# A change to a kernel

A Trainium2 kernel in raw Bass for eight cores. Each change is traced through the code before it is run; then its result is given, and at the end why.

## The inputs

From the reference program:

~~~python
D_MODEL = 1024
BATCH = 1
SEQ = 1024
DEPTH = 1
CHUNK = 64
MIX_WIDTH = D_MODEL
HG_HEADS = 4
HG_DK = 128
HG_DV = 128
HG_WIDTH = HG_HEADS * HG_DV
SW_HEADS = 8
SW_KV_HEADS = 2
SW_GROUP = SW_HEADS // SW_KV_HEADS
SW_HEAD_DIM = 64
SW_WIDTH = SW_HEADS * SW_HEAD_DIM
SW_WINDOW = 128
SW_WIN_CHUNKS = SW_WINDOW // CHUNK
IN_SIZES = (HG_HEADS * HG_DK, HG_HEADS * HG_DK, HG_WIDTH, HG_WIDTH,
            SW_WIDTH, SW_KV_HEADS * SW_HEAD_DIM, SW_KV_HEADS * SW_HEAD_DIM)
IN_OFFS = tuple(int(v) for v in np.cumsum((0,) + IN_SIZES))
IN_COLS = IN_OFFS[-1]
PEER_HEADS = 8
PEER_NKEYS = 128
PEER_NEXP = PEER_NKEYS * PEER_NKEYS
PEER_DKEY = 256
PEER_HALF = PEER_DKEY // 2
PEER_TOPK = 16
PEER_BLOCK = 128
RMS_EPS = 1e-6
kernel_name = "hymba_hgrn2_swa_peer_block"
_drawn_inputs = setup_inputs
def setup_inputs(seed: int = 0) -> dict:
    key = jax.random.key(seed)
    ks = jax.random.split(key, 13)
    f32 = jnp.float32
    nrm = lambda k, shp, sc: jax.random.normal(k, shp, f32) * sc
    return {
        "x": nrm(ks[0], (BATCH, SEQ, D_MODEL), 1.0),
        "norm1_g": 1.0 + nrm(ks[1], (DEPTH, D_MODEL), 0.02),
        "w_in": nrm(ks[2], (DEPTH, D_MODEL, IN_COLS), D_MODEL ** -0.5),
        "hg_lb_logits": nrm(ks[3], (DEPTH + 1, HG_HEADS * HG_DK), 1.0),
        "hg_norm_g": 1.0 + nrm(ks[4], (DEPTH, HG_WIDTH), 0.02),
        "sw_sinks": nrm(ks[5], (DEPTH, SW_HEADS), 0.5),
        "w_out": nrm(ks[6], (DEPTH, MIX_WIDTH, D_MODEL), MIX_WIDTH ** -0.5),
        "norm2_g": 1.0 + nrm(ks[7], (DEPTH, D_MODEL), 0.02),
        "peer_wq": nrm(ks[8], (DEPTH, D_MODEL, PEER_HEADS * PEER_DKEY), D_MODEL ** -0.5),
        "peer_subkeys": nrm(ks[9], (DEPTH, PEER_HEADS, 2, PEER_NKEYS, PEER_HALF), PEER_HALF ** -0.5),
        "peer_u": nrm(ks[10], (DEPTH, PEER_NEXP, D_MODEL), D_MODEL ** -0.5),
        "peer_v": nrm(ks[11], (DEPTH, PEER_NEXP, D_MODEL), PEER_HEADS ** -0.5),
        "final_norm_g": 1.0 + nrm(ks[12], (D_MODEL,), 0.02),
    }
def setup_inputs(seed=0):
    import zlib
    import numpy as np
    out = dict(_drawn_inputs(seed))
    spreads = {}
    factors = {'hg_norm_g': 9.397, 'sw_sinks': 24.164, 'final_norm_g': 24.101, 'norm2_g': 11.208}
    for name, (base, spread) in spreads.items():
        noise = np.random.default_rng([zlib.crc32(name.encode()), seed]).standard_normal(out[name].shape)
        drawn = base * np.exp(spread * noise) if base else spread * noise
        out[name] = __import__('jax').numpy.asarray(drawn.astype(out[name].dtype))
    for name, factor in factors.items():
        out[name] = (out[name] * factor).astype(out[name].dtype)
    return out
~~~

## The kernel

This version passes the check below. Parts that the changes do not touch are left out, as marked.

~~~python
from contextlib import ExitStack
import numpy as np
import concourse.bass as bass
from concourse import mybir
P = 128
F32 = mybir.dt.float32
U32 = mybir.dt.uint32
ALU = mybir.AluOpType
ACT = mybir.ActivationFunctionType
AX_X = mybir.AxisListType.X
NCORES = 8
D = 1024
SEQ = 1024
DC = D // P
HC = DC // 2
HG = 4
HW = HG * P
SW_HEADS, SW_KV, HD, T = 8, 2, 64, 64
GROUP = SW_HEADS // SW_KV
KV = 2 * SW_KV * HD
LEVELS = 6
PH, NKEYS, TOPK = 8, 128, 16
NHK = PH * TOPK
UNITS = PH // 2
EPS = 1e-6
LOG_FLOOR = 1e-18
ARG_CAP = 80.0
LN_SCALE = 2.0 ** -52
ROOT_START = float(0x5f3759df)
NEG = -3.0e38
SCRATCH = 4096
RING = 7
DIAGS = 8
ORDER = [3, 2, 1, 0, 7, 6, 5, 4]
XBUF = [0, 1, 1, 0, 1, 0, 2, 1]
BLOCKS = len(ORDER)
BATCHES = [slice(0, 1), slice(1, 2), slice(2, 4), slice(4, 8)]
QUARTER = [0, 1, 2, 3, 2, 3, 0, 1]
SMALL = 2 * DC + HG + GROUP + TOPK
PARTS = {"q": (0, HW), "z": (HW, HW), "i": (2 * HW, HW), "gate": (3 * HW, HW),
         "swq": (4 * HW, SW_HEADS * HD), "swkv": (4 * HW + SW_HEADS * HD, KV)}
def batch_of(column):
    return next(n for n, cols in enumerate(BATCHES) if column < cols.stop)
def is_own(n):
    return n % 4 == 0
def shape_constants():
# ... lines 47 to 57 left out
        to = u[:, None]
# ... lines 59 to 75 left out
    iota = np.tile(np.arange(TOPK, dtype=np.float32), (P, 1))
    shared = {"c_tables": np.concatenate([ident, pair, later], 1), "c_iota": iota,
              "c_levels": np.concatenate([sums.reshape(T, -1), level.reshape(T, -1)], 1)}
    return shared, np.stack([first, alibi]), np.stack([alibi, alibi])
class Steps:
    def __init__(self, eng, sem):
        self.eng, self.sem, self.n = eng, sem, 0
    def mark(self, ins):
        self.n += 1
        ins.then_inc(self.sem, 1)
        return self.n
    def until(self, n):
        self.eng.wait_ge(self.sem, n)
    def step(self, ins):
        self.until(self.mark(ins))
def row(ap, width):
    return ap.rearrange("(o n) -> o n", o=1).broadcast_to([P, width])
def inverse_root(nc, s, r, x, tmp):
    if r.shape[1] == 1:
        s.step(nc.vector.scalar_tensor_tensor(tmp, r, r, x, ALU.mult, ALU.mult))
    else:
        s.step(nc.vector.tensor_tensor(tmp, r, r, ALU.mult))
        s.step(nc.vector.tensor_tensor(tmp, tmp, x, ALU.mult))
    s.step(nc.vector.tensor_scalar(tmp, tmp, -0.5, 1.5, ALU.mult, ALU.add))
    s.step(nc.vector.tensor_tensor(r, r, tmp, ALU.mult))
def own_inverse_root(nc, s, r, x, tmp):
    bits, start = tmp.bitcast(U32), r.bitcast(U32)
    s.step(nc.vector.tensor_scalar(bits, x.bitcast(U32), 1, None, ALU.logical_shift_right))
    s.step(nc.vector.tensor_scalar(start, bits, -1.0, ROOT_START, ALU.mult, ALU.add))
    for _ in range(3):
        inverse_root(nc, s, r, x, tmp)
def build(nc, a):
    with ExitStack() as ctx:
        def sb(name, shape, dt=F32):
            return ctx.enter_context(nc.sbuf_tensor(name, shape, dt))
        def sem(name):
            return ctx.enter_context(nc.semaphore(name))
        ps = ctx.enter_context(nc.psum_tensor("ps", [P, 8, 512], F32))
# ... lines 114 to 117 left out
        tiny, unit, undo = sb("tiny", [P, 1]), sb("unit", [P, 1]), sb("undo", [P, 1])
        esink = sb("esink", [P, GROUP])
        stat, own_root = sb("stat", [P, 4, BLOCKS]), sb("own_root", [P, 2])
        lb2 = sb("lb2", [P, 2, HW])
        wzi = sb("wzi", [P, 2, DC, HW])
        pool_mem = sb("pool", [P, 3 * DC * HW + DC * KV])
        wout = sb("wout", [P, DC, D])
        wq_a_mem = sb("wq_a", [P, DC * HW])
        x_mem = sb("xblk", [P, 3 * DC * P + SMALL])
        x2 = [x_mem[:, n * DC * P:(n + 1) * DC * P].rearrange("p (c t) -> p c t", c=DC) for n in (2, 0, 1)]
        x_first, small = x_mem[:, 2 * DC * P:], x_mem[:, 3 * DC * P:]
        g1c, g2c, hgnc, sink, iota = (small[:, at:at + n] for at, n in ((0, DC), (DC, DC), (2 * DC, HG), (2 * DC + HG, GROUP), (2 * DC + HG + GROUP, TOPK)))
        ez, rz, ff, ffo, acc, kk, vp, vo, kd, kdo = (sb(n, [P, HW]) for n in ("ez", "rz", "ff", "ffo", "acc", "kk", "vp", "vo", "kd", "kdo"))
        dec, pick = sb("dec", [P, LEVELS + 1, T]), sb("pick", [P, LEVELS + 1, T])
        ke = pick[:, 0:LEVELS]
        attn = sb("attn", [P, HG, T])
        qT, kT, qb = sb("qT", [P, HG, T]), sb("kT", [P, HG, T]), sb("qb", [P, HG, T])
        state, btot = sb("state", [P, HG, P]), sb("btot", [P, HG])
        swq, kvn = sb("swq", [P, 2 * P]), sb("kvn", [P, 2, P])
        swT = sb("swT", [P, 4, P])
# ... lines 138 to 160 left out
        chunk = DC * HW
        def streamed(at, width):
            return pool_mem[:, at:at + DC * width].rearrange("p (c n) -> p c n", c=DC)
        w_q, w_gate, w_swq, w_swkv = streamed(0, HW), streamed(2 * chunk, HW), streamed(chunk, HW), streamed(3 * chunk, KV)
# ... lines 165 to 169 left out
        x_own = [x2[0], wq_a_mem[:, 0:DC * P].rearrange("p (c t) -> p c t", c=DC)]
        raw_parts = h2_a[:, 0:HW]
        natural = [wout[:, k, :] for k in range(BLOCKS)]
        pT = swT
# ... lines 174 to 179 left out
        def bank(n, k=1, parts=None):
            v = ps[:, n:n + k, :].rearrange("p a b -> p (a b)")
            return v if parts is None else v.rearrange("p (h t) -> p h t", h=parts)
        B_I, B_SUF, B_KDV, B_Q, B_S = 1, 2, 3, 6, 7
        B_PART, B_SWKV, B_QT, B_KT, B_TR, B_SC, B_PT, B_OT = (4, 6), (5, 1), (6, 5), (7, 5), (7, 2), (4, 2), (7, 3), (5, 3)
        B_D, B_LS, B_O, B_ON, B_Y, B_XT, B_H2, B_ACC = (6, 5), (4, 5), (7, 5), (6, 1), (5, 0), (4, 1), (2, 2), (4, 5)
        B_END, B_LB, B_DUP, B_BT = 0, 6, (5, 6), 6
        OWN = slice(T, P)
        def z_bank(n):
            return bank({1: 4, 6: B_Q}.get(n, 0))
        L = {n: sem(n) for n in ("x4_in wz0_in wz1_in wz2_in wz3_in wi0_in wi1_in wi2_in wi3_in lb_in q0_in q1_in gate0_in gate1_in swq_in swkv_in tables_in alibi_in "
                                 "wout_in xs_in gf_in out_sem").split()}
        x_in = [sem(f"x_in{n}") for n in range(BLOCKS)]
        nat_in = [sem(f"nat_in{n}") for n in range(BLOCKS)]
        wq_in, sk_in = ([sem(f"{name}{n}") for n in range(PH)] for name in ("wq_in", "sk_in"))
        uv_in = [sem(f"uv_in{n}") for n in range(RING)]
        S = {n: sem(n) for n in ("tab lbsm lbps lb xe dup dup_sb raw lexp ss ms rs ready xg xp z cap ex f logf suf esuf acc kd i vp stp part qg e_silu x_silu silu "
                                 "swkv kv_sb QT qT KT kT TR swT SC s p pn PT pT OT mixsw Dp E QK hs at kdv state bt bt_sb "
                                 "O osq oms ors on ON mixhg y x1 xsq xpr xms xrs xroot XT hT q_ps qn qT_ps qnT s_ps ss_sb "
                                 "H2 h2 sx gx rows gates dot diag vd fin").split()}
        act_steps, dve_steps = sem("act_steps"), sem("dve_steps")
        block = ctx.enter_context(nc.Block())
        @block.sync
        def _(sp):
            def load(to, src, done):
                sp.dma_start(to, src).then_inc(done, 16)
            def own_half_in(to, part, half):
                cs = slice(half * HC, (half + 1) * HC)
                load(to[:, cs], a["w_" + part][:, cs], L[f"{part}{half}_in"])
            def projection_in(k, part):
                for n in range(DC // 2):
                    cs = slice(2 * n, 2 * n + 2)
                    load(wzi[:, k, cs], a["w_" + part][:, cs], L[f"w{part}{n}_in"])
            def x_block(n):
                load(x2[XBUF[n]], a["xT"][ORDER[n]], x_in[n])
            def squares_input(k):
                load(natural[k], a["x"][ORDER[k]], nat_in[k])
            def queries_in(unit):
                load(wq_of[unit], a["w_query"][QUARTER[unit]], wq_in[unit])
            def keys_in(unit):
                load(skT[:, unit % 2], a["subkeysT"][:, 4 * QUARTER[unit]:4 * QUARTER[unit] + 4], sk_in[unit])
            load(x_first, a["x_first"], x_in[0])
            load(lb2[0:1].rearrange("p k n -> p (k n)"), a["hg_lb_logits"], L["lb_in"])
            projection_in(0, "z")
            squares_input(0)
            x_block(1)
            projection_in(1, "i")
            squares_input(1)
            load(tables[:].rearrange("p n t -> p (n t)"), a["c_tables"], L["tables_in"])
            load(levels[T:].rearrange("p n t -> p (n t)"), a["c_levels"], L["tables_in"])
            for half in range(2):
                own_half_in(w_q, "q", half)
                own_half_in(w_gate, "gate", half)
            load(x_own[1], a["xT"][ORDER[4]], L["x4_in"])
            load(w_swq, a["w_swq"], L["swq_in"])
            load(w_swkv, a["w_swkv"], L["swkv_in"])
# ... lines 236 to 240 left out
            load(st[:], a["alibi"][0], L["alibi_in"])
            sp.wait_ge(S["swkv"], 1)
            x_block(3)
            load(xs[0], a["x_own"][0], L["xs_in"])
# ... lines 245 to 247 left out
            keys_in(1)
            sp.wait_ge(S["part"], 2)
            for unit in range(3):
                queries_in(unit)
# ... lines 252 to 282 left out
        def _(pool):
            def scale_x(n):
                pool.wait_ge(x_in[n], 16)
                x = x2[XBUF[n]]
                nc.gpsimd.tensor_tensor(x, x, g1c.unsqueeze(2).broadcast_to([P, DC, P]), ALU.mult).then_inc(S["xp"], 1)
            def gather(s):
                if s >= RING:
                    pool.wait_ge(S["vd"], s - RING + 1)
                elif s == 0:
                    pool.wait_ge(S["q_ps"], 1)
                elif s == 2:
                    pool.wait_ge(S["q_ps"], 2)
                elif s == 4:
                    pool.wait_ge(S["swkv"], 2)
                at = lead_row[:] if s == 0 else rows[:, s // TOPK, s % TOPK:s % TOPK + 1]
                pool.indirect_dma_start(rings[s % RING], None, a["peer_uv"],
                                        bass.IndirectOffsetOnAxis(ap=at, axis=0)).then_inc(uv_in[s % RING], 16)
            pool.wait_ge(x_in[0], 16)
            scale_x(1)
            pool.wait_ge(L["x4_in"], 16)
            nc.gpsimd.tensor_tensor(x_own[1], x_own[1], g1c.unsqueeze(2).broadcast_to([P, DC, P]), ALU.mult).then_inc(S["xe"], 1)
            for n in range(2, 7):
                scale_x(n)
            for s in range(NHK):
                if s == 0:
                    pool.wait_ge(S["rows"], 1)
                elif s == 1:
                    pool.wait_ge(S["rows"], 2)
                elif s == TOPK // 2:
                    pool.wait_ge(S["rows"], 3)
                elif s % TOPK == 0:
                    pool.wait_ge(S["rows"], s // TOPK + 3)
                gather(s)
                if s == 18:
                    scale_x(7)
        @block.vector
        def _(dve):
            s = Steps(dve, dve_steps)
            v = nc.vector
            lb, neg_omlb = lb2[:, 0, :], lb2[:, 1, :]
            def scale_x(n):
                dve.wait_ge(x_in[n], 16)
                for half in range(2):
                    cs = slice(half * HC, (half + 1) * HC)
                    x = x2[XBUF[n]][:, cs]
                    v.tensor_tensor(x, x, g1c[:, cs].unsqueeze(2).broadcast_to([P, HC, P]), ALU.mult).then_inc(S["xg"], 1)
            def inverse_norms(b):
                cols = BATCHES[b]
                dve.wait_ge(S["ss"], cols.stop)
                s.step(v.tensor_scalar(stat[:, 1, cols], stat[:, 0, cols], 1.0 / D, EPS, ALU.mult, ALU.add))
                dve.sem_inc(S["ms"], 1)
                dve.wait_ge(S["rs"], b + 1)
                inverse_root(nc, s, stat[:, 2, cols], stat[:, 1, cols], stat[:, 3, cols])
                dve.sem_inc(S["ready"], 1)
            def cap(n):
                dve.wait_ge(S["z"], n + 1)
                v.tensor_scalar(ez[:], z_bank(n), stat[:, 2, n:n + 1], ARG_CAP, ALU.mult, ALU.min).then_inc(S["cap"], 1)
            def keys_and_forget(n):
                dve.wait_ge(S["ex"], n + 1)
                if n > 0 and is_own(n - 1):
                    dve.wait_ge(S["logf"], n)
                    dve.wait_ge(S["KT"], n // 4 + 1)
                elif n % 4 > 1:
                    dve.wait_ge(S["acc"], 2 * (n // 4) + n % 4 - 1)
# ... lines 347 to 352 left out
            def decayed_keys(n):
                dve.wait_ge(S["esuf"], n + 1)
                to = kdo if is_own(n) else kd
                v.tensor_tensor(to[:], to[:], kk[:], ALU.mult).then_inc(S["kd"], 1)
            def add_to_later(n):
                dve.wait_ge(S["logf"], n + 1)
                if n % 4 == 1:
                    v.tensor_tensor(acc[0:T], ff[0:T], ffo[0:T], ALU.add)
                    v.tensor_copy(acc[T:], ff[T:]).then_inc(S["acc"], 1)
                else:
                    dve.wait_ge(S["suf"], n + 1)
                    v.tensor_tensor(acc[:], acc[:], ff[:], ALU.add).then_inc(S["acc"], 1)
            def cap_silu(g):
                dve.wait_ge(S["qg"], g + 1)
                v.tensor_scalar(e_silu, qg[:], -ARG_CAP, -1.0, ALU.max, ALU.mult).then_inc(S["e_silu"], 1)
            def silu(g):
                dve.wait_ge(S["x_silu"], g + 1)
                s.step(v.scalar_tensor_tensor(e_silu, e_silu, 1.0, r_silu, ALU.add, ALU.mult))
                s.step(v.scalar_tensor_tensor(e_silu, e_silu, 2.0, r_silu, ALU.subtract, ALU.mult))
                v.scalar_tensor_tensor(qg[:], e_silu, -1.0, qg[:], ALU.mult, ALU.mult).then_inc(S["silu"], 1)
            def window_scores(g):
                dve.wait_ge(L["alibi_in"], 16 * (g + 1))
                dve.wait_ge(S["SC"], g + 1)
                scores = ps[:, B_SC[g]:B_SC[g] + 2, 0:2 * P].rearrange("p a (i t) -> p a i t", i=2)
                st4 = st[:].rearrange("p (a i) t -> p a i t", a=2)
# ... lines 378 to 382 left out
            def window_probs(g):
                dve.wait_ge(S["p"], g + 1)
                s.step(v.reduce_sum(ssum[:, 0, :], st[:], AX_X))
                s.step(v.tensor_tensor(ssum[:, 0, :], ssum[:, 0, :], esink[:], ALU.add))
                s.step(v.reciprocal(ssum[:, 1, :], ssum[:, 0, :]))
                v.tensor_tensor(st[:], st[:], ssum[:, 1, :].unsqueeze(2).broadcast_to([P, GROUP, P]), ALU.mult).then_inc(S["pn"], 1)
            def decayed(g, h):
                n = HG * g + h
                dve.wait_ge(S["E"], n + 1)
                if h == 0:
                    dve.wait_ge(S["qT"], g + 1)
                    dve.wait_ge(S["kT"], g + 1)
                if n > 0:
                    dve.wait_ge(S["at"], n)
                v.tensor_tensor(qb[:, h], qT[:, h], dec[:, LEVELS], ALU.mult)
                if g == 0:
                    v.tensor_copy(btot[:, h:h + 1], dec[:, LEVELS, T - 1:T])
                v.tensor_tensor(ke, dec[:, 0:LEVELS], kT[:, h].unsqueeze(1).broadcast_to([P, LEVELS, T]), ALU.mult)
                v.tensor_tensor(dec[:, 0:LEVELS], dec[:, 0:LEVELS], qT[:, h].unsqueeze(1).broadcast_to([P, LEVELS, T]), ALU.mult).then_inc(S["QK"], 1)
            def weights(g, h):
                n = HG * g + h
                dve.wait_ge(S["hs"], n + 1)
                scores = ps[OWN, B_LS[g], 0:(LEVELS + 1) * T].rearrange("p (n t) -> p n t", n=LEVELS + 1)
                s.step(v.tensor_tensor(pick[OWN], scores, level[OWN], ALU.mult))
                v.reduce_sum(attn[OWN, h, :], pick[OWN].rearrange("p n t -> p t n"), AX_X).then_inc(S["at"], 1)
# ... lines 408 to 418 left out
                v.tensor_tensor(st[OWN], st[OWN], ostat[OWN, 1, :].unsqueeze(2).broadcast_to([T, HG, P]), ALU.mult).then_inc(S["on"], 1)
            def mixed(g):
                dve.wait_ge(S["ON"], g + 1)
                v.tensor_tensor(mix_hg[:], bank(B_ON[g])[:, 0:HG * T].rearrange("p (h t) -> p h t", h=HG),
                                hgnc.unsqueeze(2).broadcast_to([P, HG, T]), ALU.mult).then_inc(S["mixhg"], 1)
            def first_x(g):
                dve.wait_ge(S["y"], g + 1)
                dve.wait_ge(L["xs_in"], 16 * (g + 1))
                v.tensor_tensor(xs[g], xs[g], bank(B_Y[g]), ALU.add).then_inc(S["x1"], 1)
# ... lines 428 to 457 left out
            def finish(g):
                inverse_norm(2 + g, B_END)
                if g == 0:
                    dve.wait_ge(L["gf_in"], 16)
                v.scalar_tensor_tensor(xs[g], bank(B_ACC[g]), xstat[:, 1, 2 + g:3 + g], gf, ALU.mult, ALU.mult).then_inc(S["fin"], 1)
            def first8(pair_of):
                return [s.mark(v.max(vals[:, 0:8], src)) for src, vals, _ in pair_of][-1]
            def drop8(pair_of, width):
                for n, (src, vals, idx) in enumerate(pair_of):
                    v.max_index(idx[:, 0:8], vals[:, 0:8], src)
                    done = s.mark(v.match_replace(rest[:, n, 0:width], vals[:, 0:8], src, NEG))
                s.until(done)
            def next8(pair_of, width):
                s.until([s.mark(v.max(vals[:, 8:16], rest[:, n, 0:width])) for n, (_, vals, _) in enumerate(pair_of)][-1])
            def find8(pair_of, width):
                s.until([s.mark(v.max_index(idx[:, 8:16], vals[:, 8:16], rest[:, n, 0:width]))
                         for n, (_, vals, idx) in enumerate(pair_of)][-1])
            def against_best(k):
                s.step(v.tensor_tensor(gates[:, k, :], best[:], best[:, 0:1].broadcast_to([P, TOPK]), ALU.subtract))
                dve.sem_inc(S["sx"], 1)
# ... lines 478 to 555 left out
            def slot(n):
                g = n // (NHK // 2)
                dve.wait_ge(uv_in[n % RING], 16 * (n // RING) + 16)
                if n % (NHK // 2) == 0:
                    dve.wait_ge(S["h2"], 2 * (g + 1))
                v.scalar_tensor_tensor(u[n % RING], u[n % RING], 1.0, h2[g], ALU.mult, ALU.mult,
                                       accum_out=dots[:, n:n + 1]).then_inc(S["dot"], 1)
            def chosen(k, lo, hi):
                for step in range(lo, hi):
                    choose(k, step)
            def slots(lo, hi):
                for n in range(lo, hi):
                    slot(n)
# ... lines 569 to 616 left out
            v.tensor_copy(state[:], bank(B_KDV, 1, HG)).then_inc(S["state"], 1)
# ... lines 618 to 760 left out
            def squares(k):
                act.wait_ge(nat_in[k], 16)
                f(natural[k], natural[k], ACT.Square, accum_out=stat[:, 0, k:k + 1]).then_inc(S["ss"], 1)
            def root(b):
                cols = BATCHES[b]
                act.wait_ge(S["ms"], b + 1)
                s.step(f(stat[:, 2, cols], stat[:, 1, cols], ACT.Ln))
                f(stat[:, 2, cols], stat[:, 2, cols], ACT.Exp, scale=-0.5).then_inc(S["rs"], 1)
            def exps(n):
                act.wait_ge(S["cap"], n + 1)
                s.step(f(ez[:], ez[:], ACT.Exp))
                s.step(f(rz[:], ez[:], ACT.Ln, bias=unit[:], scale=LN_SCALE))
                f(rz[:], rz[:], ACT.Exp, bias=undo[:], scale=-1.0).then_inc(S["ex"], 1)
            def log_forget(n):
                act.wait_ge(S["f"], n + 1)
                if is_own(n) and n > 0:
                    act.wait_ge(S["Dp"], HG)
                f((ffo if is_own(n) else ff)[:], ff[:], ACT.Ln, bias=tiny[:]).then_inc(S["logf"], 1)
            def decay_suffix(n):
                act.wait_ge(S["suf"], n + 1)
                if n % 4 > 1:
                    act.wait_ge(S["stp"], n)
                elif n == 4:
                    act.wait_ge(S["kdv"], 1)
                f((kdo if is_own(n) else kd)[:], bank(B_SUF), ACT.Exp).then_inc(S["esuf"], 1)
            def values(n):
                act.wait_ge(S["i"], n + 1)
                if n % 4 > 1:
                    act.wait_ge(S["stp"], n)
                elif n == 4:
                    act.wait_ge(S["kdv"], 1)
                act.wait_ge(S["ready"], batch_of(n) + 1)
                f((vo if is_own(n) else vp)[:], bank(B_I), ACT.Copy, scale=stat[:, 2, n:n + 1]).then_inc(S["vp"], 1)
            def own_roots(g):
                act.wait_ge(S["dup"], g + 1)
                copy(own_root[:, g:g + 1], bank(B_DUP[g])[:, 0:1]).then_inc(S["dup_sb"], 1)
            def second_parts():
                act.wait_ge(S["part"], 2)
                copy(raw_parts, bank(B_PART[1])).then_inc(S["raw"], 1)
            def lower_bounds():
                act.wait_ge(S["lbps"], 1)
                for k in range(2):
                    done = copy(lb2[:, k], bank(B_LB + k))
                done.then_inc(S["lb"], 1)
            def part_scaled(g):
                act.wait_ge(S["part"], g + 1)
                act.wait_ge(S["dup_sb"], g + 1)
                if g > 0:
                    act.wait_ge(S["on"], g)
                    act.wait_ge(S["raw"], 1)
                f(qg[:], raw_parts if g > 0 else bank(B_PART[g]), ACT.Copy, scale=own_root[:, g:g + 1]).then_inc(S["qg"], 1)
            def exps_silu(g):
                act.wait_ge(S["e_silu"], g + 1)
                s.step(f(e_silu, e_silu, ACT.Exp))
                s.step(f(r_silu, e_silu, ACT.Ln, bias=unit[:], scale=LN_SCALE))
                f(r_silu, r_silu, ACT.Exp, bias=undo[:], scale=-1.0).then_inc(S["x_silu"], 1)
            def window_scaled(g):
                act.wait_ge(S["swkv"], g + 1)
                act.wait_ge(S["dup_sb"], g + 1)
                if g > 0:
                    act.wait_ge(S["y"], g)
                to = bank(B_SWKV[g])
                f(swq[:], to[:, 0:KV], ACT.Copy, scale=own_root[:, g:g + 1])
                f(kvn[:].rearrange("p n d -> p (n d)"), to[:, KV:2 * KV], ACT.Copy, scale=stat[:, 2, 4 * g:4 * g + 1]).then_inc(S["kv_sb"], 1)
            def queries_turned(g):
                act.wait_ge(S["QT"], g + 1)
                copy(qT[:], bank(B_QT[g])[:, 0:HG * T].rearrange("p (h t) -> p h t", h=HG)).then_inc(S["qT"], 1)
            def keys_turned(g):
                act.wait_ge(S["KT"], g + 1)
                copy(kT[:], bank(B_KT[g])[:, 0:HG * T].rearrange("p (h t) -> p h t", h=HG)).then_inc(S["kT"], 1)
            def window_turned(g):
                act.wait_ge(S["TR"], g + 1)
                act.wait_ge(S["silu"], g + 1)
                copy(swT[:], bank(B_TR[g], 1, 4)).then_inc(S["swT"], 1)
            def window_exps(g):
                act.wait_ge(S["s"], g + 1)
                f(esink[:], esink[:], ACT.Exp)
                f(st[:], st[:], ACT.Exp).then_inc(S["p"], 1)
            def probs_turned(g):
                act.wait_ge(S["PT"], g + 1)
                copy(pT[:], bank(B_PT[g], 1, GROUP)).then_inc(S["pT"], 1)
            def window_mixed(g):
                act.wait_ge(S["OT"], g + 1)
                if g > 0:
                    act.wait_ge(S["y"], g)
                copy(mix_sw, bank(B_OT[g])[:, 0:HG * T].rearrange("p (h t) -> p h t", h=HG)).then_inc(S["mixsw"], 1)
            def level_decays(g, h):
                n = HG * g + h
                act.wait_ge(S["Dp"], n + 1)
                if n > 0:
                    act.wait_ge(S["hs"], n)
                f(dec[:].rearrange("p n t -> p (n t)"), bank(B_D[g])[:, 0:(LEVELS + 1) * T], ACT.Exp).then_inc(S["E"], 1)
            def output_squares(g):
                act.wait_ge(S["O"], g + 1)
                for h in range(HG):
                    f(st[OWN, h], bank(B_O[g], 1, HG)[OWN, h, :], ACT.Square, accum_out=ostat[OWN, 0, h:h + 1]).then_inc(S["osq"], 1)
            def output_root():
                act.wait_ge(S["oms"], 1)
                s.step(f(ostat[OWN, 1, :], ostat[OWN, 0, :], ACT.Ln))
                f(ostat[OWN, 1, :], ostat[OWN, 1, :], ACT.Exp, scale=-0.5).then_inc(S["ors"], 1)
            def x_squares(k):
                if k < 2:
                    act.wait_ge(S["x1"], k + 1)
                else:
                    act.wait_ge(S["vd"], NHK // 2 * (k - 1))
                junk = raw_parts if k == 0 else st[:].rearrange("p i t -> p (i t)")
                f(junk, xs[k] if k < 2 else bank(B_ACC[k - 2]), ACT.Square, accum_out=sumsq[:, k:k + 1]).then_inc(S["xsq"], 1)
            def x_root(k):
                act.wait_ge(S["xms"], k + 1)
                s.step(f(xstat[:, 1, k:k + 1], xstat[:, 0, k:k + 1], ACT.Ln))
                f(xstat[:, 1, k:k + 1], xstat[:, 1, k:k + 1], ACT.Exp, scale=-0.5).then_inc(S["xrs"], 1)
            def peer_queries(k):
                act.wait_ge(S["q_ps"], k + 1)
                if k > 0:
                    act.wait_ge(S["qT_ps"], k)
                copy(qn[:].rearrange("p n d -> p (n d)"), bank(B_Q)[:, 0:2 * P]).then_inc(S["qn"], 1)
            def peer_turned(k):
                act.wait_ge(S["qT_ps"], k + 1)
                if k > 0:
                    act.wait_ge(S["s_ps"], k)
                copy(qnT[:].rearrange("p n d -> p (n d)"), bank(B_Q)[:, 2 * P:4 * P]).then_inc(S["qnT"], 1)
            def peer_scores(k):
                act.wait_ge(S["s_ps"], k + 1)
                act.wait_ge(S["xroot"], k // UNITS + 1)
                if k > 1:
                    act.wait_ge(S["sx"], k - 1)
                f(ss[:, k % 2].rearrange("p n d -> p (n d)"), bank(B_S)[:, 0:2 * P], ACT.Copy,
                  scale=xstat[:, 1, k // UNITS:k // UNITS + 1]).then_inc(S["ss_sb"], 1)
            def normed_rows(g):
                act.wait_ge(S["H2"], g + 1)
                act.wait_ge(S["xroot"], g + 1)
                for half in range(2):
                    f(h2[g][:, half * HW:(half + 1) * HW], bank(B_H2[g] + half), ACT.Copy, scale=xstat[:, 1, g:g + 1]).then_inc(S["h2"], 1)
            def gate_exps(k):
                act.wait_ge(S["sx"], k + 1)
                f(gates[:, k, :], gates[:, k, :], ACT.Exp).then_inc(S["gx"], 1)
# ... lines 897 to 906 left out
            def second_half_out(g):
                act.wait_ge(S["fin"], g + 1)
                act.dma_start(a["out"][g * T:(g + 1) * T, HW:D], xs[g][T:, :]).then_inc(L["out_sem"], 16)
            def exps_and_logs():
                nc.scalar.preload_act_table_set("natural_log_exp_and_others")
            def slots(lo, hi):
                for n in range(lo, hi):
                    slot(n)
            def total_decays():
                act.wait_ge(S["bt"], 1)
                act.wait_ge(S["state"], 2)
                f(btot[:], bank(B_BT)[:, 0:HG], ACT.Exp).then_inc(S["bt_sb"], 1)
# ... lines 919 to 1076 left out
            slots(105, NHK)
            exps_and_logs()
            x_squares(3)
            x_root(3)
            second_half_out(1)
        @block.tensor
        def _(pe):
            mm, tr = nc.tensor.matmul, nc.tensor.transpose
            def x_ready(n):
                if n == 0:
                    pe.wait_ge(S["xg"], 2)
                else:
                    pe.wait_ge(S["xp"], n)
            def forgets(n, lo=0, hi=DC):
                if lo == 0:
                    x_ready(n)
                    if n == 6:
                        pe.wait_ge(S["qnT"], 3)
                    elif n > 1:
                        pe.wait_ge(S["cap"], min(n, 6))
                for c in range(lo, hi):
                    if n == 0 and c % 2 == 0:
                        pe.wait_ge(L[f"wz{c // 2}_in"], 16)
                    done = mm(z_bank(n), x2[XBUF[n]][:, c, :], wzi[:, 0, c, :], start=(c == 0), stop=(c == DC - 1))
                if hi == DC:
                    done.then_inc(S["z"], 1)
            def values(n, lo=0, hi=DC):
                if lo == 0:
                    if n > 0:
                        pe.wait_ge(S["vp"], n)
                    if n == 4:
                        pe.wait_ge(S["kv_sb"], 2)
                for c in range(lo, hi):
                    if n == 0 and c % 2 == 0:
                        pe.wait_ge(L[f"wi{c // 2}_in"], 16)
                    done = mm(bank(B_I), x2[XBUF[n]][:, c, :], wzi[:, 1, c, :], start=(c == 0), stop=(c == DC - 1))
                if hi == DC:
                    done.then_inc(S["i"], 1)
            def suffix(n):
                pe.wait_ge(S["logf"], n + 1)
                if n % 4 > 0:
                    pe.wait_ge(S["esuf"], n)
                if is_own(n):
                    if n > 0:
                        pe.wait_ge(S["s"], 2)
                    for half in range(2):
                        hs = slice(half * T, (half + 1) * T)
                        done = mm(bank(B_SUF)[hs], later[hs, hs], ffo[hs], start=True, stop=True)
                else:
                    mm(bank(B_SUF), later[:], ff[:], start=True, stop=False)
                    if n % 4 == 1:
                        done = mm(bank(B_SUF), ones[0:T, :], ffo[0:T, :], start=False, stop=True)
                    else:
                        pe.wait_ge(S["acc"], 2 * (n // 4) + n % 4 - 1)
                        done = mm(bank(B_SUF), ones[:], acc[:], start=False, stop=True)
                done.then_inc(S["suf"], 1)
            def state_step(n):
                pe.wait_ge(S["kd"], n + 1)
                pe.wait_ge(S["vp"], n + 1)
                if n == 4:
                    pe.wait_ge(S["state"], 2)
                    pe.wait_ge(S["mixsw"], 2)
                keys, vals, rows_of = (kdo, vo, slice(0, T)) if is_own(n) else (kd, vp, slice(0, P))
                for h in range(HG):
                    hs = slice(h * P, (h + 1) * P)
                    done = mm(bank(B_KDV, 1, HG)[:, h, :], keys[rows_of, hs], vals[rows_of, hs], start=(n % 4 == 0 and h == 0), stop=(n % 4 == 3 and h == HG - 1))
                done.then_inc(S["stp"], 1)
            def own_state():
                pe.wait_ge(S["state"], 1)
                for h in range(HG):
                    hs = slice(h * P, (h + 1) * P)
                    done = mm(bank(B_KDV, 1, HG)[:, h, :], kdo[OWN, hs], vo[OWN, hs], start=True, stop=True)
                done.then_inc(S["kdv"], 1)
            def total_decays():
                pe.wait_ge(S["acc"], 5)
                pe.wait_ge(S["qnT"], UNITS)
                for h in range(HG):
                    done = mm(bank(B_BT)[:, h:h + 1], acc[:, h * P:(h + 1) * P], ones[:, 0:1], start=True, stop=True)
                done.then_inc(S["bt"], 1)
            def keys_turned(g):
                pe.wait_ge(S["f"], 4 * g + 1)
                if g == 0:
                    pe.wait_ge(L["tables_in"], 32)
                else:
                    pe.wait_ge(S["qT"], 2)
                for h in range(HG):
                    done = tr(bank(B_KT[g])[:, h * T:(h + 1) * T], kk[OWN, h * P:(h + 1) * P], ident[OWN, OWN])
                done.then_inc(S["KT"], 1)
            def queries_turned(g):
                pe.wait_ge(S["silu"], g + 1)
                if g > 0:
                    pe.wait_ge(S["xms"], 1)
                else:
                    pe.wait_ge(S["raw"], 1)
                for h in range(HG):
                    done = tr(bank(B_QT[g])[:, h * T:(h + 1) * T], qg[0:T, h * P:(h + 1) * P], ident[0:T, 0:T])
                done.then_inc(S["QT"], 1)
            def queries_and_gate(g, lo=0, hi=DC):
                if g == 0:
                    pe.wait_ge(S["cap"], 2)
# ... lines 1177 to 1179 left out
                for c in range(lo, hi):
                    if g == 0 and c % HC == 0:
                        pe.wait_ge(L[f"q{c // HC}_in"], 16)
                        pe.wait_ge(L[f"gate{c // HC}_in"], 16)
                    mm(bank(B_PART[g])[0:T], own[:, c, :], w_q[:, c, :], start=(c == 0), stop=(c == DC - 1))
                    done = mm(bank(B_PART[g])[OWN], own[:, c, :], w_gate[:, c, :], start=(c == 0), stop=(c == DC - 1))
                if hi == DC:
                    done.then_inc(S["part"], 1)
            def window_projected(g):
                if g == 0:
                    pe.wait_ge(L["swq_in"], 16)
                    pe.wait_ge(L["swkv_in"], 16)
                    pe.wait_ge(S["dup_sb"], 1)
                else:
                    pe.wait_ge(S["vp"], 4)
                x = x2[XBUF[4 * g]]
                to = bank(B_SWKV[g])
                for c in range(DC):
                    for kv in range(SW_KV):
                        mm(to[kv * T:(kv + 1) * T, 0:KV], x[:, c, T:], w_swq[:, c, kv * KV:(kv + 1) * KV], start=(c == 0), stop=(c == DC - 1))
                for c in range(DC):
                    done = mm(to[:, KV:2 * KV], x[:, c, :], w_swkv[:, c, :], start=(c == 0), stop=(c == DC - 1))
                done.then_inc(S["swkv"], 1)
            def window_turned(g):
                pe.wait_ge(S["kv_sb"], g + 1)
                if g == 0:
                    pe.wait_ge(S["kT"], 1)
                else:
                    pe.wait_ge(S["h2"], 2)
# ... lines 1209 to 1212 left out
                mm(to[0:T, 3, :], kvn[:, 0, T:], ident[:], start=True, stop=True)
                mm(to[T:, 3, :], kvn[:, 0, 0:T], ident[:], start=True, stop=True).then_inc(S["TR"], 1)
            def window_scores(g):
                pe.wait_ge(S["swT"], g + 1)
                if g == 0:
                    pe.wait_ge(S["qg"], 1)
                else:
                    pe.wait_ge(S["state"], 2)
                for n in range(2):
                    for odd in range(2):
                        rows_of = slice(odd * T, (odd + 1) * T)
                        for kv in range(SW_KV):
                            ts = slice(kv * T, (kv + 1) * T)
                            done = mm(ps[ts, B_SC[g] + odd, n * P:(n + 1) * P], swT[rows_of, n, ts], swT[rows_of, 2 + (kv ^ odd), :],
                                      start=True, stop=True)
                done.then_inc(S["SC"], 1)
            def probs_turned(g):
                pe.wait_ge(S["pn"], g + 1)
                for i in range(GROUP):
                    done = tr(bank(B_PT[g], 1, GROUP)[:, i, :], st[:, i, :], ident[:])
                done.then_inc(S["PT"], 1)
            def window_outputs(g):
                pe.wait_ge(S["pT"], g + 1)
                for i in range(GROUP):
                    odd, n = divmod(i, 2)
                    for kv in range(SW_KV):
                        at = (kv * 2 + n) * T
                        done = mm(ps[odd * T:(odd + 1) * T, B_OT[g], at:at + T], kvn[:, 1, kv * HD:(kv + 1) * HD],
                                  pT[:, i, kv * T:(kv + 1) * T], start=True, stop=True)
                done.then_inc(S["OT"], 1)
            def level_sums(g, h):
                n = HG * g + h
                if h == 0:
                    pe.wait_ge(S["logf"], 4 * g + 1)
                    pe.wait_ge(S["qT"], g + 1)
                    pe.wait_ge(S["kT"], g + 1)
                else:
                    pe.wait_ge(S["E"], n)
                    if g > 0:
                        pe.wait_ge(S["at"], n)
                mm(bank(B_D[g])[:, 0:(LEVELS + 1) * T], ffo[OWN, h * P:(h + 1) * P], sums[OWN], start=True, stop=True).then_inc(S["Dp"], 1)
            def level_scores(g, h):
                n = HG * g + h
                pe.wait_ge(S["QK"], n + 1)
                if h > 0:
                    pe.wait_ge(S["at"], n)
                elif g == 0:
                    pe.wait_ge(S["s"], 1)
                for m in range(LEVELS):
                    mm(ps[OWN, B_LS[g], m * T:(m + 1) * T], ke[:, m, :], dec[:, m, :], start=True, stop=True)
                mm(ps[OWN, B_LS[g], LEVELS * T:(LEVELS + 1) * T], kT[:, h, :], qT[:, h, :], start=True, stop=True).then_inc(S["hs"], 1)
            def outputs_inside(g):
                pe.wait_ge(S["at"], HG * (g + 1))
                if g == 0:
                    pe.wait_ge(S["pT"], 1)
                else:
                    pe.wait_ge(S["state"], 3)
                for h in range(HG):
                    mm(bank(B_O[g])[OWN, h * P:(h + 1) * P], attn[OWN, h, :], vo[OWN, h * P:(h + 1) * P], start=(h == 0), stop=False)
            def outputs_from_state(g):
                pe.wait_ge(S["state"], 1 + 2 * g)
                for h in range(HG):
                    done = mm(bank(B_O[g])[OWN, h * P:(h + 1) * P], qb[:, h, :], state[:, h, :], start=False, stop=(h == HG - 1))
                done.then_inc(S["O"], 1)
# ... lines 1277 to 1299 left out
            def turned_x(g):
                pe.wait_ge(S["x1"], g + 1)
                pe.wait_ge(S["at"], HG * (g + 1))
                for c in range(HC):
                    done = tr(bank(B_XT[g], 1, HC)[:, c, :], xs[g][:, c * P:(c + 1) * P], ident[:])
                done.then_inc(S["XT"], 1)
            def halves_summed(k, where):
                pe.wait_ge(S["xsq"], k + 1)
                mm(bank(where)[:, 0:1], pair[:], sumsq[:, k:k + 1], start=True, stop=True).then_inc(S["xpr"], 1)
# ... lines 1309 to 1326 left out
            def peer_turned(k):
                pe.wait_ge(S["qn"], k + 1)
                for n in range(2):
                    done = tr(bank(B_Q)[:, (2 + n) * P:(3 + n) * P], qn[:, n, :], ident[:])
                done.then_inc(S["qT_ps"], 1)
# ... lines 1332 to 1341 left out
            def normed_rows(g):
                pe.wait_ge(S["state"], 2 + g)
                pe.wait_ge(S["esuf"], 4 * (g + 1))
                for half in range(2):
# ... lines 1346 to 1350 left out
            def slot(n):
                g, m = divmod(n, NHK // 2)
                pe.wait_ge(S["diag"], n + 1)
                for half in range(2):
                    done = mm(bank(B_ACC[g])[half * T:(half + 1) * T], diag[:, n % DIAGS], vr[n % RING][:, half * HW:(half + 1) * HW],
                              start=(m == 0), stop=(m == NHK // 2 - 1))
                done.then_inc(S["vd"], 1)
            def slots(lo, hi):
                for n in range(lo, hi):
                    slot(n)
            def joined_x(g):
                pe.wait_ge(S["x1"], g + 1)
                for half in range(2):
                    hs = slice(half * T, (half + 1) * T)
                    mm(bank(B_ACC[g])[hs], ident[:, hs], xs[g], start=False, stop=False)
            def lower_bounds():
                pe.wait_ge(S["tab"], 1)
                pe.wait_ge(S["lbsm"], 1)
                for k in range(2):
                    done = mm(bank(B_LB + k), ones[0:1, :], lb2[0:1, k], start=True, stop=True)
                done.then_inc(S["lbps"], 1)
            def own_roots(g):
                pe.wait_ge(L["tables_in"], 32)
                pe.wait_ge(S["ready"], len(BATCHES) if g > 0 else 1)
                if g > 0:
                    pe.wait_ge(S["E"], HG)
                mm(bank(B_DUP[g])[:, 0:1], pair[OWN], stat[OWN, 2, 4 * g:4 * g + 1], start=True, stop=True).then_inc(S["dup"], 1)
            forgets(0, 0, 6)
            lower_bounds()
            forgets(0, 6, DC)
            values(0)
            forgets(1)
            values(1, 0, HC)
            keys_turned(0)
            suffix(0)
            own_roots(0)
            values(1, HC, DC)
            queries_and_gate(0)
            state_step(0)
# ... lines 1390 to 1397 left out
            window_scores(0)
            forgets(3)
            level_scores(0, 0)
            level_sums(0, 1)
            suffix(2)
            probs_turned(0)
            values(2)
            level_scores(0, 1)
            level_sums(0, 2)
            suffix(3)
            window_outputs(0)
            state_step(2)
            values(3, 0, HC)
            level_scores(0, 2)
            level_sums(0, 3)
            mixed_out(0, 1, mix_sw)
            values(3, HC, DC)
            own_roots(1)
            level_scores(0, 3)
            state_step(3)
            outputs_inside(0)
            outputs_from_state(0)
# ... lines 1420 to 1582 left out
def lay_out(inputs):
    def arr(n):
        return np.ascontiguousarray(inputs[n])
    def parts_first(w):
        return np.ascontiguousarray(w.reshape(DC, P, -1).transpose(1, 0, 2))
    def by_halves(v):
        return np.ascontiguousarray(v.reshape(-1, T, 2, HW).transpose(0, 2, 1, 3).reshape(-1, P, HW))
    shared, first, alibi = shape_constants()
    w_in, wq = arr("w_in")[0], arr("peer_wq")[0]
    for n, (at, width) in PARTS.items():
# ... lines 1593 to 1596 left out
    small = [arr(g)[0].reshape(DC, P).T for g in ("norm1_g", "norm2_g")] + [arr("hg_norm_g")[0].reshape(HG, P).T]
# ... lines 1598 to 1600 left out
    shared["gf"] = by_halves(np.broadcast_to(arr("final_norm_g"), (T, D)))[0]
    shared["peer_uv"] = np.concatenate([arr("peer_u")[0], arr("peer_v")[0]], 1)
    x = arr("x")[0]
    padded = np.concatenate([np.zeros(((NCORES - 1) * T, D), x.dtype), x], 0)
    maps = []
    for c in range(NCORES):
        mine = np.ascontiguousarray(padded[c * T:c * T + BLOCKS * P].reshape(BLOCKS, P, D))
        own = np.stack([mine[3, T:], mine[7, T:]])
        turned = np.ascontiguousarray(mine.reshape(BLOCKS, P, DC, P).transpose(0, 3, 2, 1))
        maps.append({**shared, "x": mine, "xT": turned, "x_first": np.concatenate([turned[ORDER[0]].reshape(P, -1)] + small, 1), "x_own": by_halves(own),
                     "alibi": first if c == 0 else alibi})
    return maps
def kernel(**inputs):
    import concourse.bacc as bacc
    from concourse.bass_utils import run_bass_kernel_spmd
    nc = bacc.Bacc("TRN2", target_bir_lowering=False, num_devices=1, dynamic_dma_scratch_size=SCRATCH)
    maps = lay_out(inputs)
    a = {name: nc.dram_tensor(name, v.shape, mybir.dt.from_np(v.dtype), kind="ExternalInput").ap()
         for name, v in maps[0].items()}
    a["out"] = nc.dram_tensor("out", (P, D), F32, kind="ExternalOutput").ap()
    build(nc, a)
    result = run_bass_kernel_spmd(nc, maps, core_ids=list(range(NCORES)))
    both = np.stack([result.results[c]["out"].reshape(2, T, D) for c in range(NCORES)], 1)
    return both.reshape(1, SEQ, D)
~~~

## The check

Each version is built for the chip and then run in the instruction-level simulator with its race detector on. The run must end, and the outputs must be finite and agree with the reference within bounds. A version can fail by a data race, a semaphore race, a deadlock, NaN or inf, wrong values, a read of memory that it has not written, or a refusal by the build. The simulator fills memory that was never written with NaN and refuses most reads of bytes that still belong to an earlier tile.

## Change 1, to the kernel above

~~~diff
--- before.py
+++ after.py
@@ -124,8 +124,9 @@
         wout = sb("wout", [P, DC, D])
         wq_a_mem = sb("wq_a", [P, DC * HW])
         x_mem = sb("xblk", [P, 3 * DC * P + SMALL])
-        x2 = [x_mem[:, n * DC * P:(n + 1) * DC * P].rearrange("p (c t) -> p c t", c=DC) for n in (2, 0, 1)]
-        x_first, small = x_mem[:, 2 * DC * P:], x_mem[:, 3 * DC * P:]
+        x2 = [x_mem[:, n * DC * P:(n + 1) * DC * P].rearrange("p (c t) -> p c t", c=DC) for n in range(2)]
+        small, x_first = x_mem[:, 2 * DC * P:2 * DC * P + SMALL], x_mem[:, 2 * DC * P:]
+        x2.insert(0, x_mem[:, 2 * DC * P + SMALL:].rearrange("p (c t) -> p c t", c=DC))
         g1c, g2c, hgnc, sink, iota = (small[:, at:at + n] for at, n in ((0, DC), (DC, DC), (2 * DC, HG), (2 * DC + HG, GROUP), (2 * DC + HG + GROUP, TOPK)))
         ez, rz, ff, ffo, acc, kk, vp, vo, kd, kdo = (sb(n, [P, HW]) for n in ("ez", "rz", "ff", "ffo", "acc", "kk", "vp", "vo", "kd", "kdo"))
         dec, pick = sb("dec", [P, LEVELS + 1, T]), sb("pick", [P, LEVELS + 1, T])
@@ -187,14 +188,14 @@
         OWN = slice(T, P)
         def z_bank(n):
             return bank({1: 4, 6: B_Q}.get(n, 0))
-        L = {n: sem(n) for n in ("x4_in wz0_in wz1_in wz2_in wz3_in wi0_in wi1_in wi2_in wi3_in lb_in q0_in q1_in gate0_in gate1_in swq_in swkv_in tables_in alibi_in "
+        L = {n: sem(n) for n in ("x0b_in x4_in wz0_in wz1_in wz2_in wz3_in wi0_in wi1_in wi2_in wi3_in lb_in q0_in q1_in gate0_in gate1_in swq_in swkv_in tables_in alibi_in "
                                  "wout_in xs_in gf_in out_sem").split()}
         x_in = [sem(f"x_in{n}") for n in range(BLOCKS)]
         nat_in = [sem(f"nat_in{n}") for n in range(BLOCKS)]
         wq_in, sk_in = ([sem(f"{name}{n}") for n in range(PH)] for name in ("wq_in", "sk_in"))
         uv_in = [sem(f"uv_in{n}") for n in range(RING)]
         S = {n: sem(n) for n in ("tab lbsm lbps lb xe dup dup_sb raw lexp ss ms rs ready xg xp z cap ex f logf suf esuf acc kd i vp stp part qg e_silu x_silu silu "
-                                 "swkv kv_sb QT qT KT kT TR swT SC s p pn PT pT OT mixsw Dp E QK hs at kdv state bt bt_sb "
+                                 "swq swkv kv_sb QT qT KT kT TR swT SC s p pn PT pT OT mixsw Dp E QK hs at kdv state bt bt_sb "
                                  "O osq oms ors on ON mixhg y x1 xsq xpr xms xrs xroot XT hT q_ps qn qT_ps qnT s_ps ss_sb "
                                  "H2 h2 sx gx rows gates dot diag vd fin").split()}
         act_steps, dve_steps = sem("act_steps"), sem("dve_steps")
@@ -206,8 +207,8 @@
             def own_half_in(to, part, half):
                 cs = slice(half * HC, (half + 1) * HC)
                 load(to[:, cs], a["w_" + part][:, cs], L[f"{part}{half}_in"])
-            def projection_in(k, part):
-                for n in range(DC // 2):
+            def projection_in(k, part, lo=0, hi=DC // 2):
+                for n in range(lo, hi):
                     cs = slice(2 * n, 2 * n + 2)
                     load(wzi[:, k, cs], a["w_" + part][:, cs], L[f"w{part}{n}_in"])
             def x_block(n):
@@ -218,12 +219,16 @@
                 load(wq_of[unit], a["w_query"][QUARTER[unit]], wq_in[unit])
             def keys_in(unit):
                 load(skT[:, unit % 2], a["subkeysT"][:, 4 * QUARTER[unit]:4 * QUARTER[unit] + 4], sk_in[unit])
-            load(x_first, a["x_first"], x_in[0])
+            half = SMALL + HC * P
+            load(x_first[:, 0:half], a["x_first"][:, 0:half], x_in[0])
             load(lb2[0:1].rearrange("p k n -> p (k n)"), a["hg_lb_logits"], L["lb_in"])
-            projection_in(0, "z")
+            projection_in(0, "z", 0, 1)
+            load(x_first[:, half:], a["x_first"][:, half:], L["x0b_in"])
+            projection_in(0, "z", 1)
             squares_input(0)
+            projection_in(1, "i", 0, 2)
             x_block(1)
-            projection_in(1, "i")
+            projection_in(1, "i", 2)
             squares_input(1)
             load(tables[:].rearrange("p n t -> p (n t)"), a["c_tables"], L["tables_in"])
             load(levels[T:].rearrange("p n t -> p (n t)"), a["c_levels"], L["tables_in"])
@@ -293,6 +298,8 @@
                 elif s == 2:
                     pool.wait_ge(S["q_ps"], 2)
                 elif s == 4:
+                    pool.wait_ge(S["swq"], 2)
+                elif s == 6:
                     pool.wait_ge(S["swkv"], 2)
                 at = lead_row[:] if s == 0 else rows[:, s // TOPK, s % TOPK:s % TOPK + 1]
                 pool.indirect_dma_start(rings[s % RING], None, a["peer_uv"],
@@ -321,8 +328,8 @@
             v = nc.vector
             lb, neg_omlb = lb2[:, 0, :], lb2[:, 1, :]
             def scale_x(n):
-                dve.wait_ge(x_in[n], 16)
                 for half in range(2):
+                    dve.wait_ge(L["x0b_in"] if n == 0 and half == 1 else x_in[n], 16)
                     cs = slice(half * HC, (half + 1) * HC)
                     x = x2[XBUF[n]][:, cs]
                     v.tensor_tensor(x, x, g1c[:, cs].unsqueeze(2).broadcast_to([P, HC, P]), ALU.mult).then_inc(S["xg"], 1)
@@ -1083,9 +1090,7 @@
         def _(pe):
             mm, tr = nc.tensor.matmul, nc.tensor.transpose
             def x_ready(n):
-                if n == 0:
-                    pe.wait_ge(S["xg"], 2)
-                else:
+                if n > 0:
                     pe.wait_ge(S["xp"], n)
             def forgets(n, lo=0, hi=DC):
                 if lo == 0:
@@ -1095,6 +1100,8 @@
                     elif n > 1:
                         pe.wait_ge(S["cap"], min(n, 6))
                 for c in range(lo, hi):
+                    if n == 0 and c % HC == 0:
+                        pe.wait_ge(S["xg"], c // HC + 1)
                     if n == 0 and c % 2 == 0:
                         pe.wait_ge(L[f"wz{c // 2}_in"], 16)
                     done = mm(z_bank(n), x2[XBUF[n]][:, c, :], wzi[:, 0, c, :], start=(c == 0), stop=(c == DC - 1))
@@ -1196,7 +1203,8 @@
                 to = bank(B_SWKV[g])
                 for c in range(DC):
                     for kv in range(SW_KV):
-                        mm(to[kv * T:(kv + 1) * T, 0:KV], x[:, c, T:], w_swq[:, c, kv * KV:(kv + 1) * KV], start=(c == 0), stop=(c == DC - 1))
+                        done = mm(to[kv * T:(kv + 1) * T, 0:KV], x[:, c, T:], w_swq[:, c, kv * KV:(kv + 1) * KV], start=(c == 0), stop=(c == DC - 1))
+                done.then_inc(S["swq"], 1)
                 for c in range(DC):
                     done = mm(to[:, KV:2 * KV], x[:, c, :], w_swkv[:, c, :], start=(c == 0), stop=(c == DC - 1))
                 done.then_inc(S["swkv"], 1)
@@ -1375,9 +1383,8 @@
                 if g > 0:
                     pe.wait_ge(S["E"], HG)
                 mm(bank(B_DUP[g])[:, 0:1], pair[OWN], stat[OWN, 2, 4 * g:4 * g + 1], start=True, stop=True).then_inc(S["dup"], 1)
-            forgets(0, 0, 6)
+            forgets(0)
             lower_bounds()
-            forgets(0, 6, DC)
             values(0)
             forgets(1)
             values(1, 0, HC)
@@ -1404,9 +1411,9 @@
             values(2)
             level_scores(0, 1)
             level_sums(0, 2)
-            suffix(3)
             window_outputs(0)
             state_step(2)
+            suffix(3)
             values(3, 0, HC)
             level_scores(0, 2)
             level_sums(0, 3)
@@ -1607,7 +1614,7 @@
         mine = np.ascontiguousarray(padded[c * T:c * T + BLOCKS * P].reshape(BLOCKS, P, D))
         own = np.stack([mine[3, T:], mine[7, T:]])
         turned = np.ascontiguousarray(mine.reshape(BLOCKS, P, DC, P).transpose(0, 3, 2, 1))
-        maps.append({**shared, "x": mine, "xT": turned, "x_first": np.concatenate([turned[ORDER[0]].reshape(P, -1)] + small, 1), "x_own": by_halves(own),
+        maps.append({**shared, "x": mine, "xT": turned, "x_first": np.concatenate(small + [turned[ORDER[0]].reshape(P, -1)], 1), "x_own": by_halves(own),
                      "alibi": first if c == 0 else alibi})
     return maps
 def kernel(**inputs):
~~~

### Trace

1. The hunks, in order.
- `x_mem`: `small` moves to column 2048; the block used as `x2[0]` moves behind it.
- Semaphores `x0b_in` and `S["swq"]` are added.
- `projection_in` gains `lo, hi`.
- The first load is cut in two, and the `x_block(1)` load moves between the `wi` loads.
- `gather`: s=4 waits for `swq` 2, s=6 for `swkv` 2.
- DVE `scale_x` waits per half.
- PE `x_ready(0)` loses its `xg` wait; `forgets(0)` waits for `xg` per half.
- `window_projected` increments `swq`.
- `forgets(0)` is made whole, with `lower_bounds()` after it.
- `suffix(3)` moves behind `window_outputs(0)` and `state_step(2)`.
- The host concatenates `small` first.

2. Layout. `DC*P` is 1024 and SMALL is 16+4+4+16 = 40, so `x_mem` has 3112 columns. The list starts as [0:1024, 1024:2048]; `x2.insert(0, ...)` puts 2088:3112 in front. Thus x2[0] is 2088.., x2[1] is 0.. and x2[2] is 1024.., so the old numbering holds and XBUF keeps its meaning. `small` is 2048:2088, and `x_first` spans 2048:3112, 1064 columns. The host array is 40 + 1024 columns in the same order, and `small + [turned...]` joins two lists, as the old expression did. The x offsets in `x_first` and in `x2[0]` agree at column 40.

3. Do any other views name `x_mem` by absolute columns? The printed views are `x2`, `x_first` and `small`. The lines defining `rings`, `wq_of`, `skT` and `h2_a` are left out. A view of 2048:3072 there would now cover `small`, but nothing printed shows one. This stays an unseen risk.

4. The split load. `half` = 40 + 512 = 552. The first DMA brings `small` and chunks 0..3 and raises `x_in[0]` to 16; the second brings 512 columns, chunks 4..7, and raises `x0b_in`. Each DMA has its own semaphore, so full counts are unambiguous. DVE half 0 waits for `x_in[0]` and covers chunks 0..3 with `g1c`, which is in the first DMA. Half 1 waits for `L["x0b_in"]`. For n>0 both halves wait for `x_in[n]`.
Pool waits for `x_in[0]` only to read `g1c` in `scale_x(1)`, and then writes x2[1]. That is still covered.

5. Does PE read a chunk before it is scaled? In `forgets(0)`, c=0 waits for `xg` 1, c=4 waits for `xg` 2, and c=2, 6 wait only for weights. Chunks 0..3 belong to the first increment and 4..7 to the second, on one strict FIFO engine. `values(0)` follows on PE after `xg` 2, as do `queries_and_gate(0)` and `window_projected(0)`. The next write of x2[0], `x_block(3)`, stands behind `sp.wait_ge(S["swkv"], 1)`, after all those matmuls. No gap here.

6. Weight loads. `projection_in(0,"z",0,1)` gives n=0 and `(0,"z",1)` gives n=1,2,3; "i" gives 0,1 then 2,3. All eight semaphores are raised once. `x_block(1)` writes x2[1] for the first time, so its new place has no earlier user to respect.

7. `lower_bounds()` later. It waits for `tab` and `lbsm` and writes banks 6 and 7. What now comes before it on PE is matmuls 6 and 7 of `forgets(0)`, which wait for `wz3_in`, a DMA with no wait ahead of it on the queue. `xg` 2 was already required before `lower_bounds` in the old order, so no new engine edge exists. Bank 0 receives `z`, separate from banks 6 and 7. `values(0)` and `forgets(1)` still follow and use banks 1 and 4. Next use of bank 7 is `keys_turned(0)`, still behind `S["f"]`.

8. `swq` increment. The last kv=1, c=7 matmul carries it. The Trainium skill's TensorE page says matmuls start and complete in program order, so all kv=0 matmuls are finished too. It counts 1 for g=0 and 2 for g=1. The KV matmul group afterwards opens with `start=True` in the same bank; it clears bits, not data, and no query matmul of that g follows it. The tensor also called "swq" shares the name with a semaphore, as "acc" and "state" do already. Semaphores: 23 in L, 39 in lists, 90 in S and 2 step ones, 154 in all.

9. The gathers. A ring slot is one 2048-wide row of `peer_uv`. `pool_mem` has 14336 columns, the width of seven such slots. `w_swkv` is 8*256 = 2048 columns at 12288, exactly the last slot's width; `w_swq` is 4096, two slots. The old waits imply that slots 4..6 held what window projection reads: two slots of `w_swq` and one of `w_swkv`. Splitting at s=6 matches: gathers 4 and 5 overwrite `w_swq` after `swq` 2, and gather 6 overwrites `w_swkv` after `swkv` 2. s=5 inherits the wait of s=4. s>=7 waits for `vd` as before. The definition of `rings` is left out; the widths fit, and a mapping where slots 4 or 5 touch `w_swkv` is not shown.

10. `suffix(3)` moved. It waits for `logf` 4, `esuf` 3 and `acc` 2. Does anything that `window_outputs(0)` (pT 1) or `state_step(2)` (kd 3, vp 3) needs wait for `suf` 4? On ACT only `decay_suffix(3)` waits for `suf` 4, and it also waits for `stp` 3, which `state_step(2)` raises. In the passing code `stp` 3 already lay behind pT 1, kd 3 and vp 3, so ACT's pT and vp 3 must come before `decay_suffix(3)`, and DVE's kd 3 before any wait on `esuf` 4.

11. The DVE side: `add_to_later(n)` waits for `suf` n+1. Is n=3 called before kd 3? Acc counts answer: `suffix(3)` needs acc 2 (n=1, 2), `suffix(6)` needs 3 and `suffix(7)` needs 4, total 5. With n=5,6,7 giving 3,4,5, n=3 is never added. No cycle follows.

12. Did the moved waits protect the passed blocks? `window_outputs(0)` writes bank 5. Its earlier DVE reader is `window_scores`, ordered by s, p, pn, PT, pT; its ACT readers by `kv_sb`. `state_step(2)` has its own kd and vp waits and uses bank 3. So neither relied on `logf` 4.

13. Is `suffix(3)` now late for its inputs? It reads `ff` and `acc`. `ff` is next written by `keys_and_forget(4)` behind `ex` 5, hence behind z 5 from `forgets(4)`, which comes after `forgets(3)` and after the printed stretch. `acc` is next written by `add_to_later(5)`, behind `logf` 6 and z 6. Both remain after `suffix(3)` in PE order. Bank 2 is read by ACT before `esuf` 3.

14. Weighing. No printed line gives a fault. The riskiest new access is gather 4 and 5 over `w_swq` while the KV matmuls still run; `pool.wait_ge(S["swq"], 2)` with in-order matmul completion closes it, given the slot widths. What remains are the unseen aliases of `x_mem` and `rings`. The forecast is a pass.

Verdict before the run: it passes the check (chance of passing: 84 in 100).

### Result

The version passed the check. It also gave the right result on a Trainium2 chip.

## Why change 1 passed

A near version failed with a semaphore race:

~~~text
SemaphoreRace: Pool (I-130) waits for semaphore $122 x_in0 >= 16, which can be met by SP (I-52) (incremented it to 16) and also by SP (I-55) (incremented it to 32): on hardware the wait may pass after either.
~~~

From that version to this one:

~~~diff
--- before.py
+++ after.py
@@ -189,5 +189,5 @@
         def z_bank(n):
             return bank({1: 4, 6: B_Q}.get(n, 0))
-        L = {n: sem(n) for n in ("x4_in wz0_in wz1_in wz2_in wz3_in wi0_in wi1_in wi2_in wi3_in lb_in q0_in q1_in gate0_in gate1_in swq_in swkv_in tables_in alibi_in "
+        L = {n: sem(n) for n in ("x0b_in x4_in wz0_in wz1_in wz2_in wz3_in wi0_in wi1_in wi2_in wi3_in lb_in q0_in q1_in gate0_in gate1_in swq_in swkv_in tables_in alibi_in "
                                  "wout_in xs_in gf_in out_sem").split()}
         x_in = [sem(f"x_in{n}") for n in range(BLOCKS)]
@@ -224,5 +224,5 @@
             load(lb2[0:1].rearrange("p k n -> p (k n)"), a["hg_lb_logits"], L["lb_in"])
             projection_in(0, "z", 0, 1)
-            load(x_first[:, half:], a["x_first"][:, half:], x_in[0])
+            load(x_first[:, half:], a["x_first"][:, half:], L["x0b_in"])
             projection_in(0, "z", 1)
             squares_input(0)
@@ -330,5 +330,5 @@
             def scale_x(n):
                 for half in range(2):
-                    dve.wait_ge(x_in[n], 16 * (half + 1))
+                    dve.wait_ge(L["x0b_in"] if n == 0 and half == 1 else x_in[n], 16)
                     cs = slice(half * HC, (half + 1) * HC)
                     x = x2[XBUF[n]][:, cs]
~~~

The easiest place to break was the first block, which now arrives in two DMAs. `load(x_first[:, 0:half], ..., x_in[0])` brings the 40 columns of `small` and chunks 0 to 3. The second brings chunks 4 to 7 and raises `L["x0b_in"]`.

In the near version both raised `x_in[0]`. Its message names Pool's wait `x_in0 >= 16`, which I-52 (to 16) or I-55 (to 32) could meet. Pool runs `pool.wait_ge(x_in[0], 16)` before it multiplies by `g1c`, which only the first DMA brings.

By the Trainium skill's page on DMA, a DMA's +16 is up to 16 separate engine increments. With two DMAs in flight on one semaphore, 16 can mix parts of both, so `g1c` may not have landed. That rule comes from the message and that page. What the near version would do on a chip is not run.

Here `x_in[0]` and `x0b_in` each have one DMA. `dve.wait_ge(L["x0b_in"] if n == 0 and half == 1 else x_in[n], 16)` guards each half. PE then takes `pe.wait_ge(S["xg"], c // HC + 1)` at chunks 0 and 4, and DVE's two increments come in that order.

The early gathers likely hold too: `swq` is raised by the last query matmul, and matmuls complete in program order.

The trace in hindsight. The forecast was right. One sentence is too wide: step 11 says that `add_to_later(n)` waits for `suf` n+1, but for n = 1 and 5 it waits only for `logf`, which does not change the conclusion. Step 4 decided it: "Each DMA has its own semaphore, so full counts are unambiguous", which is exactly what the near version lacked, and it noted that Pool's wait is there for `g1c`. Step 5 closed the matmul side.

Recounted and correct: 3112 columns, `half` 552, 154 semaphores, 14336 columns in `pool_mem`.

Step 9 infers from the old waits that slots 4 and 5 hold `w_swq`, because `rings` is left out. Step 3 left open an unseen view of `x_mem`. Step 11 infers the DVE calls from the counts on `acc`. The passing run shows no fault from any of the three. Step 14 ranked the gather as the riskiest access, while the fault seen nearby was in the split load.

To carry over. When one load is cut into two DMAs, list every wait on its semaphore, on every engine, and check that each increment the wait does not count is ordered after the wait or after the increments it counts, and that the counted DMAs bring the bytes read after the wait.
